# A change to a kernel

A Trainium2 kernel in raw Bass for eight cores. Each change is traced through the code before it is run; then its result is given, and at the end why.

## The reference

~~~python
import jax, jax.numpy as jnp
from jax import lax
import numpy as np
D_MODEL = 2048
BATCH = 4
SEQ = 4096
DEPTH = 1
POOL_WIDTH = D_MODEL // 2
POOL_WINDOWS = (2, 4, 8, 16)
N_POOL_GROUPS = len(POOL_WINDOWS)
POOL_GROUP = POOL_WIDTH // N_POOL_GROUPS
CONV_WIDTH = D_MODEL // 2
CONV_KERNEL = 31
D_FF = ((8 * D_MODEL // 3 + 255) // 256) * 256
N_BRANCHES = 2
IN_WIDTH = POOL_WIDTH + 2 * CONV_WIDTH + N_BRANCHES * D_MODEL
FFN_RESIDUAL_WEIGHT = 0.5
EPS = 1e-6
kernel_name = "gated_pool_conformer_macaron_block"
def rmsnorm(x, g):
    xf = x.astype(jnp.float32)
    y = xf * lax.rsqrt(jnp.mean(xf * xf, axis=-1, keepdims=True) + EPS)
    return (y * g.astype(jnp.float32)).astype(x.dtype)
def layernorm(x, g, b):
    xf = x.astype(jnp.float32)
    mu = jnp.mean(xf, axis=-1, keepdims=True)
    var = jnp.mean(jnp.square(xf - mu), axis=-1, keepdims=True)
    y = (xf - mu) * lax.rsqrt(var + EPS)
    return (y * g.astype(jnp.float32) + b.astype(jnp.float32)).astype(x.dtype)
def swiglu_ffn(h, w_in, w_out):
    gate, up = jnp.split(h @ w_in, 2, axis=-1)
    return (jax.nn.silu(gate) * up) @ w_out
def causal_multiscale_pool(u):
    S = u.shape[1]
    uf = u.astype(jnp.float32)
    cs = jnp.pad(jnp.cumsum(uf, axis=1), ((0, 0), (1, 0), (0, 0)))
    t = jnp.arange(S)
    outs = []
    for g, w in enumerate(POOL_WINDOWS):
        sl = slice(g * POOL_GROUP, (g + 1) * POOL_GROUP)
        lo = jnp.maximum(t + 1 - w, 0)
        window_sum = cs[:, 1:, sl] - jnp.take(cs[:, :, sl], lo, axis=1)
        count = jnp.minimum(t + 1, w).astype(jnp.float32)[None, :, None]
        outs.append(window_sum / count - uf[..., sl])
    return jnp.stack(outs, axis=2).astype(u.dtype)
def causal_depthwise_conv(u, k, b):
    C = u.shape[-1]
    y = lax.conv_general_dilated(
        u, k.reshape(CONV_KERNEL, 1, C).astype(u.dtype),
        window_strides=(1,), padding=[(CONV_KERNEL - 1, 0)],
        dimension_numbers=("NWC", "WIO", "NWC"), feature_group_count=C)
    return y + b
def mixer_block(h, w_in, b_in, pool_w_grp, pool_scale, pool_w_proj,
                conv_dw, conv_b, conv_ln_g, conv_ln_b, conv_w_proj, w_out):
    B, S, _ = h.shape
    z = h @ w_in + b_in
    u_pool = z[..., :POOL_WIDTH]
    u_conv = z[..., POOL_WIDTH:POOL_WIDTH + 2 * CONV_WIDTH]
    g_logits = z[..., POOL_WIDTH + 2 * CONV_WIDTH:]
    pooled = causal_multiscale_pool(u_pool)
    mixed = jnp.einsum("bsgc,gcd->bsgd", pooled, pool_w_grp).reshape(B, S, POOL_WIDTH)
    a = (mixed * pool_scale) @ pool_w_proj
    glu = u_conv[..., :CONV_WIDTH] * jax.nn.sigmoid(u_conv[..., CONV_WIDTH:])
    c = causal_depthwise_conv(glu, conv_dw, conv_b)
    c = jax.nn.silu(layernorm(c, conv_ln_g, conv_ln_b))
    bb = c @ conv_w_proj
    g_a, g_b = jnp.split(g_logits, N_BRANCHES, axis=-1)
    merged = jax.nn.sigmoid(g_a) * a + jax.nn.sigmoid(g_b) * bb
    return merged @ w_out
def setup_inputs(seed: int = 0) -> dict:
    key = jax.random.key(seed)
    ks = jax.random.split(key, 24)
    f32 = jnp.float32
    def nrm(k, shape, fan_in, scale=1.0):
        return (jax.random.normal(k, shape, f32) * (scale * fan_in ** -0.5)).astype(f32)
    def gain(k, shape):
        return (1.0 + 0.02 * jax.random.normal(k, shape, f32)).astype(f32)
    L = DEPTH
    return {
        "x": jax.random.normal(ks[0], (BATCH, SEQ, D_MODEL), f32),
        "ffn1_norm": gain(ks[1], (L, D_MODEL)),
        "ffn1_w_in": nrm(ks[2], (L, D_MODEL, 2 * D_FF), D_MODEL),
        "ffn1_w_out": nrm(ks[3], (L, D_FF, D_MODEL), D_FF),
        "mix_norm": gain(ks[4], (L, D_MODEL)),
        "w_in": nrm(ks[5], (L, D_MODEL, IN_WIDTH), D_MODEL),
        "b_in": (0.02 * jax.random.normal(ks[6], (L, IN_WIDTH), f32)).astype(f32),
        "pool_w_grp": nrm(ks[7], (L, N_POOL_GROUPS, POOL_GROUP, POOL_GROUP), POOL_GROUP),
        "pool_scale": gain(ks[8], (L, POOL_WIDTH)),
        "pool_w_proj": nrm(ks[9], (L, POOL_WIDTH, D_MODEL), POOL_WIDTH),
        "conv_dw": nrm(ks[10], (L, CONV_KERNEL, CONV_WIDTH), CONV_KERNEL),
        "conv_b": (0.02 * jax.random.normal(ks[11], (L, CONV_WIDTH), f32)).astype(f32),
        "conv_ln_g": gain(ks[12], (L, CONV_WIDTH)),
        "conv_ln_b": (0.02 * jax.random.normal(ks[13], (L, CONV_WIDTH), f32)).astype(f32),
        "conv_w_proj": nrm(ks[14], (L, CONV_WIDTH, D_MODEL), CONV_WIDTH),
        "w_out": nrm(ks[15], (L, D_MODEL, D_MODEL), D_MODEL),
        "ffn2_norm": gain(ks[16], (L, D_MODEL)),
        "ffn2_w_in": nrm(ks[17], (L, D_MODEL, 2 * D_FF), D_MODEL),
        "ffn2_w_out": nrm(ks[18], (L, D_FF, D_MODEL), D_FF),
        "final_norm": gain(ks[19], (D_MODEL,)),
    }
def reference(x, ffn1_norm, ffn1_w_in, ffn1_w_out, mix_norm, w_in, b_in,
              pool_w_grp, pool_scale, pool_w_proj, conv_dw, conv_b, conv_ln_g, conv_ln_b,
              conv_w_proj, w_out, ffn2_norm, ffn2_w_in, ffn2_w_out, final_norm):
    for l in range(DEPTH):
        x = x + FFN_RESIDUAL_WEIGHT * swiglu_ffn(rmsnorm(x, ffn1_norm[l]), ffn1_w_in[l], ffn1_w_out[l])
        x = x + mixer_block(rmsnorm(x, mix_norm[l]), w_in[l], b_in[l],
                            pool_w_grp[l], pool_scale[l], pool_w_proj[l],
                            conv_dw[l], conv_b[l], conv_ln_g[l], conv_ln_b[l],
                            conv_w_proj[l], w_out[l])
        x = x + FFN_RESIDUAL_WEIGHT * swiglu_ffn(rmsnorm(x, ffn2_norm[l]), ffn2_w_in[l], ffn2_w_out[l])
    return rmsnorm(x, final_norm)
~~~

## The kernel

This version passes the check below. Parts that the changes do not touch are left out, as marked.

~~~python
from collections import deque
from contextlib import ExitStack
import numpy as np
import concourse.bass as bass
import concourse.mybir as mybir
from concourse.bass_utils import run_bass_kernel_spmd
F32 = mybir.dt.float32
BF16 = mybir.dt.bfloat16
F16 = mybir.dt.float16
AF = mybir.ActivationFunctionType
ALU = mybir.AluOpType
D = 2048
DFF = 5632
NKD = D // 128
# ... lines 15 to 17 left out
HALO = 32
TB = 1024
TA = TB + HALO
CHUNKS = (7, 7, 8)
CBASE = (0, 14, 28)
POOLW = 1024
CONVW = 1024
# ... lines 25 to 29 left out
PE, ACT, DVE, POOL, SP = "tensor", "scalar", "vector", "gpsimd", "sync"
ENGS = (PE, ACT, DVE, POOL, SP)
C_N1 = 0
# ... lines 33 to 36 left out
C_PSC = C_BIN + INW // 128
# ... lines 38 to 46 left out
YA0 = 59136
# ... lines 48 to 54 left out
THA0 = 163360
# ... lines 56 to 58 left out
class Buf:
    __slots__ = ("name", "w", "r", "alias")
    def __init__(self, name):
        self.name = name
        self.w = None
        self.r = []
        self.alias = ()
class Prog:
    def __init__(self, nc, stack):
        self.nc = nc
        self.stack = stack
        self.q = {e: [] for e in ENGS}
        self.sems = {}
        self.cnt = {}
        self.seen = {e: {} for e in ENGS}
        for e in ENGS:
            self.newsem(e)
    def newsem(self, key):
        self.sems[key] = self.stack.enter_context(self.nc.semaphore("s_" + str(key)))
        self.cnt[key] = 0
        return key
# ... lines 80 to 107 left out
    def op(self, eng, fn, reads=(), writes=(), semkey=None, incval=1):
        waits = self._deps(eng, reads, writes)
        key = semkey if semkey is not None else eng
        self.cnt[key] += incval
        tok = (key, self.cnt[key], eng)
        sems = self.sems
        sem = sems[key]
        def emit(e, waits=waits, fn=fn, sem=sem, incval=incval):
            for k, v in waits:
                e.wait_ge(sems[k], v)
            fn(e).then_inc(sem, incval)
        self.q[eng].append(emit)
        for b in writes:
            b.w = tok
            b.r = []
        for b in reads:
            b.r.append(tok)
        return tok
# ... lines 126 to 144 left out
    def __init__(self, ap, bufs):
        self.ap, self.bufs = ap, bufs
class Weights:
    def __init__(self, P, raw, dr, plan, staged):
        self.P, self.raw, self.dr = P, raw, dr
        self.plan = plan
        self.staged = staged
        self.asked = []
        self.units = []
        self.pos = 0
        self.ends = []
        self.freed = 0
        self.half = [Buf(f"raw{i}") for i in range(2 * NRAW)]
        self.semk = {e: [P.newsem(f"raw{e}{i}") for i in range(2 * NRAW)] for e in (POOL, SP)}
    def fits(self, key):
        size = 2 if key[0].startswith("ffn") else 1
        lo = self.pos + (self.pos % size)
        old = self.ends[self.freed - 1] if self.freed else 0
        return lo + size - old <= 2 * NRAW, lo, size
    def send(self, key):
        name, idx = key
        _, lo, size = self.fits(key)
# ... lines 167 to 169 left out
        src = self.dr[name][idx]
        n = src.shape[-1]
        dst = self.raw[:, 2048 * h:2048 * h + n]
        bufs = self.half[h:h + size]
        if name in self.staged:
            assert self.staged[name][idx].w is not None
            self.P.op(SP, lambda e: e.dma_start(out=dst, in_=src), reads=[self.staged[name][idx]], writes=bufs,
                      semkey=self.semk[SP][h], incval=16)
        else:
            self.P.op(POOL, lambda e: e.dma_start(out=dst, in_=src), writes=bufs, semkey=self.semk[POOL][h],
                      incval=16)
# ... lines 181 to 199 left out
def emit_program(nc, st, dr, plan):
    P = Prog(nc, st)
    def sb(name, shape, dt):
        return st.enter_context(nc.sbuf_tensor(name, shape, dt))
    BIG = sb("BIG", [128, BIGB // 4], F32)
    CST = sb("CST", [128, NCST], F32)
    ONES = sb("ONES", [128, 128], F32)
    RS = [sb("RSA", [128, TA], F32), sb("RSB", [128, TB], F32)]
    LNT = sb("LNT", [128, TB], F32)
# ... lines 209 to 213 left out
    def region(name, lo, nbytes):
        assert lo + nbytes <= BIGB, name
        b = Buf(name)
        marks.append((lo, lo + nbytes, b))
        return b
    def view(lo, shape, dt):
        n = int(np.prod(shape))
        sz = 4 if dt is F32 else 2
        ap = BIG[:, lo // 4:(lo + n * sz) // 4]
        if dt is not F32:
            ap = ap.bitcast(dt)
        if len(shape) == 1:
            return ap
        if len(shape) == 2:
            return ap.rearrange("p (a b) -> p a b", b=shape[1])
        if len(shape) == 3:
            return ap.rearrange("p (a b c) -> p a b c", b=shape[1], c=shape[2])
        return ap.rearrange("p (a b c d) -> p a b c d", b=shape[1], c=shape[2], d=shape[3])
    class Half:
        pass
    HA, HB, HC = Half(), Half(), Half()
    HA.i, HA.T, HA.w, HA.np, HA.off = 0, TA, TA // 4, 2, HALO
# ... lines 236 to 238 left out
    class Forms:
        def __init__(self, name, lo, w, np_):
            self.w = w
            v = view(lo, (8, np_, 7 * w), BF16).rearrange("p k n (f w) -> p k n f w", w=w)
            self.v = [v[:, :, p] for p in range(np_)]
            self.b = [[[region(f"{name}{p}_{k}_{g}", lo + ((k * np_ + p) * 7 + a) * w * 2, (z - a) * w * 2)
                        for g, (a, z) in enumerate(FG)] for k in range(8)] for p in range(np_)]
# ... lines 246 to 249 left out
    HFA = Forms("HFA", XA0, HA.w, 2)
    HIA = Forms("HIA", YA0, HA.w, 2)
    FX = Forms("FX", XB0, HB.w, 1)
    FY = Forms("FY", YB0, HB.w, 1)
    class Tile4:
        def __init__(self, name, lo, w):
            self.t = view(lo, (4, w), F32)
            self.b = [region(f"{name}q{i}", lo + i * w * 4, w * 4) for i in range(4)]
            self.w = w
            self.sem = P.newsem(name)
            self.sem2 = P.newsem(name + "g")
        def rows(self):
            return self.t.rearrange("p (m n) w -> p m (n w)", m=2)
    UTA = [Tile4(f"uta{i}", UTA0 + i * 16 * HA.w, HA.w) for i in range(8)]
    UTB = [Tile4(f"utb{i}", UTB0 + i * 16 * HB.w, HB.w) for i in range(4)]
    XTA = [Tile4(f"xta{i}", XA0 + 33792 + i * 16 * HA.w, HA.w) for i in range(4)]
    XTX = [Tile4(f"xtx{i}", XB0 + i * 8192, HB.w) for i in range(7)]
    XTY = Tile4("xty", YB0 + 49152, HB.w)
    class Sums:
        def __init__(self, name, lo):
            self.rs = view(lo, (2, 1024), F16)
            self.es = view(lo + 4096, (2, 1024), F16)
            self.d = view(lo + 8192, (1024,), F16)
            self.b = [region(f"{name}{q}", lo + 4096 * q, 4096 if q < 2 else 2048) for q in range(3)]
    SMA = Sums("sma", SMA0)
    SMB = Sums("smb", SMB0)
    class Temp:
        def __init__(self, name, lo, w):
            self.t = view(lo, (2, w), BF16)
            self.b = region(name, lo, 4 * w)
    THA = Temp("tha", THA0, HA.w)
    THB = Temp("thb", THB0, HB.w)
    class Row:
        def __init__(self, name, lo, n, dt=F32, m=1):
            sz = 4 if dt is F32 else 2
            self.t = view(lo, (n,) if m == 1 else (m, n), dt)
            self.b = region(name, lo, m * n * sz)
            self.sem = P.newsem(name)
            self.n = n
# ... lines 289 to 294 left out
    ROWP = [Row(f"rowp{i}", o + 8192 * i, TB, F32, 2) for i in range(2)]
# ... lines 296 to 299 left out
    PT = [PT0, PT1]
    GO = [UU, PT0, PT1]
# ... lines 302 to 308 left out
    LNX = [Row(f"lnx{i}", XB0 + 49152 + 4096 * i, TB) for i in range(2)]
# ... lines 310 to 312 left out
    b_HPB = [region(f"hpb{k}", YB0 + 16384 + k * TB * 2, TB * 2) for k in range(NKD)]
    class Mix:
        pass
    MXS = [Mix(), Mix()]
    for S, mx in enumerate(MXS):
        lo = (XB0 + 33792, YB0)[S]
        mx.MX = view(lo, (8, TB), BF16)
        mx.b_MX = [region(f"mx{S}_{j}", lo + j * TB * 2, TB * 2) for j in range(8)]
        lo = (XB0 + 33792 + 16384, YB0 + 49152)[S]
        mx.PLD = view(lo, (2, TB), BF16)
        mx.b_P = [region(f"pld{S}_{j}", lo + j * TB * 2, TB * 2) for j in range(2)]
        lo = (XB0 + 32768, YB0 + 7168)[S]
        mx.CN = view(lo, (8, TB), BF16)
        mx.b_CN = [region(f"cn{S}_{j}", lo + j * TB * 2, TB * 2) for j in range(8)]
        lo = (XB0, YB0 + 7168 + 16384)[S]
# ... lines 328 to 336 stand in the diff
    for a in range(n):
        lo, hi, _ = marks[order[a]]
        for c in range(a + 1, n):
            l2, h2, b2 = marks[order[c]]
            if l2 >= hi:
                break
            al[order[a]].append(b2)
            al[order[c]].append(marks[order[a]][2])
    for i in range(n):
# ... lines 346 to 355 stand in the diff
    b_LNT = Buf("LNT")
    b_CST = Buf("CST")
    b_ONES = Buf("ONES")
# ... lines 359 to 365 stand in the diff
    b_GD = [[Buf(f"gd{S}_{j}") for j in range(8)] for S in range(2)]
    b_CD = [[Buf(f"cd{S}_{j}") for j in range(8)] for S in range(2)]
    b_CND = [Buf(f"cnd{j}") for j in range(8)]
    s_cn = [P.newsem(f"cn{q}") for q in range(4)]
    b_SD = [[Buf(f"sd{S}_{j}") for j in range(NKD)] for S in range(2)]
    b_MD = [[Buf(f"md{S}_{j}") for j in range(NKD)] for S in range(2)]
    state = {"bank": 0, "tmp": 0, "stg": 0, "pe": 0.0, "dve": 0.0, "ut": 0, "mix": 0, "set": 0, "bg": 0.0, "slow": 0.0, "gate": "bg", "ffn": False, "cg2": False}
    inline = [False, False]
    normed = [False, False]
    bg = deque()
    slow = deque()
    timed = []
    held = set()
    pending = set()
# ... lines 380 to 385 stand in the diff
            i = (i + 1) % NBANK
        state["bank"] = (i + 1) % NBANK
        if hold:
            held.add(i)
        return i
    def rot(key, lst):
        i = state[key] % len(lst)
        state[key] += 1
        return lst[i]
    def cst(c):
        return CST[:, c:c + 1]
    def vec(cost, fn, reads, writes):
        state["dve"] = max(state["dve"], state["pe"] - 3.0) + cost
        P.op(DVE, fn, reads=reads, writes=writes)
    def vt(cost, out, in0, in1, op, reads, writes):
        vec(cost, lambda e: e.tensor_tensor(out=out, in0=in0, in1=in1, op=op), reads, writes)
# ... lines 402 to 404 left out
    def c1(n):
        return n / 960.0 + 0.16
    def c2(n):
        return n / 1920.0 + 0.1
    def act(out, in_, func, reads, writes, **kw):
        P.op(ACT, lambda e: e.activation(out=out, in_=in_, func=func, **kw), reads=reads, writes=writes)
    def pool_tt(out, in0, in1, op, reads, writes):
        P.op(POOL, lambda e: e.tensor_tensor(out=out, in0=in0, in1=in1, op=op), reads=reads, writes=writes)
    def dma(out, in_, reads, writes, sem):
        P.op(SP, lambda e: e.dma_start(out=out, in_=in_), reads=reads, writes=writes, semkey=sem, incval=16)
# ... lines 415 to 417 left out
                if q and state[gate] <= state["pe"]:
                    state["gate"] = gate
                    q.popleft()()
                    break
            else:
                break
    def flush(q):
        while q or timed:
            while q:
                q.popleft()()
            if timed:
                timed.pop(0)[1]()
    def stage():
        if to_stage:
            nm, i = to_stage.popleft()
# ... lines 433 to 444 stand in the diff
    def idle(us):
        state[state["gate"]] = max(state["dve"], state["pe"]) + us
    def run_timed(key=None):
        while timed and (timed[0][0] <= state["pe"] or key in pending):
            timed.pop(0)[1]()
        while deferred and deferred[0][0] not in pending:
            _, bank, fn = deferred.popleft()
            held.discard(bank)
            fn()
    def evac(key, bank, fn):
        if deferred or key in pending:
            held.add(bank)
            deferred.append((key, bank, fn))
        else:
# ... lines 459 to 468 left out
        P.op(PE, fn, reads=reads, writes=[b_bank[bank]])
# ... lines 470 to 472 left out
    def ones_sum(rhs, rbufs, bank, w, start, stop):
        P.op(PE, lambda e: e.matmul(bk(bank, w), ONES[:], rhs, start=start, stop=stop),
             reads=rbufs + [b_ONES], writes=[b_bank[bank]])
        state["pe"] += 4 * w / 2400.0
    def rstd(bank, h, t0, w):
        rs = RS[h][:, t0:t0 + w]
        act(rs, bk(bank, w), AF.Sqrt, [b_bank[bank], b_CST], [b_RS[h]], bias=cst(C_EPS))
        vec(w * 6 / 960.0, lambda e: e.reciprocal(out=rs, in_=rs), [b_RS[h]], [b_RS[h]])
    def all_stats(h, T):
        bks = []
        for t0, w in groups(T):
            bks.append(nbank(True))
            ones_sum(RS[h][:, t0:t0 + w], [b_RS[h]], bks[-1], w, True, True)
        for (t0, w), bank in zip(groups(T), bks):
            rstd(bank, h, t0, w)
            held.discard(bank)
# ... lines 489 to 496 left out
                then()
        later(us, fin)
    PRODUCTS = ((("raw", 0), 3), (("raw", 3), 2), (("d", 0), 6), (("rs", 1), 0), (("rs", 0), 1), (("es", 0), 4),
                (("es", 1), 5))
    def make_sums(ws, sm, nk, part):
        L = nk * 128
        rq = ws.ap.rearrange("p (q l) -> p q l", q=4)
        rb = ws.bufs
        if part == 0:
            vt(c2(L), sm.d[:, 0:L], rq[:, 0, :], rq[:, 3, :], ALU.add, rb, [sm.b[2]])
        elif part == 1:
            vt(c2(2 * L), sm.rs[:, :, 0:L], rq[:, 0::2, :], rq[:, 1::2, :], ALU.add, rb, [sm.b[0]])
        else:
            vt(c2(2 * L), sm.es[:, :, 0:L], rq[:, 2:0:-1, :], rq[:, 0::3, :], ALU.subtract, rb, [sm.b[1]])
# ... lines 511 to 517 stand in the diff
        for p in range(len(tiles)):
            lo = 4 * state["set"]
            state["set"] ^= 1
            G, H, V, U = range(lo, lo + 4)
            held.update((G, H, V, U))
            t, tb = tiles[p].t, tiles[p].b
            for step, ((kind, a), f) in enumerate(PRODUCTS):
                if kind == "raw":
                    A, rb = rawv[:, a, :], ws.bufs
                elif kind == "rs":
                    A, rb = sm.rs[:, a, :], sm.b[0:1]
                elif kind == "es":
                    A, rb = sm.es[:, a, :], sm.b[1:2]
                else:
                    A, rb = sm.d, sm.b[2:3]
                def part(B, A, f, ks, start, stop):
# ... lines 534 to 544 stand in the diff
                    act(bk(V, w), bk(G, w), AF.Copy, [b_bank[G]], [b_bank[V]])
                elif step == 1:
                    act(t[:, 0, :], bk(U, w), AF.Copy, [b_bank[U]], [tb[0]])
                elif step == 2:
                    act(bk(H, w), bk(G, w), AF.Copy, [b_bank[G]], [b_bank[H]])
                    while late:
                        late.popleft()()
                elif step == 4:
                    act(t[:, 1:3, :], PSUM[:, V:V + 2, 0:w], AF.Copy, [b_bank[V], b_bank[U]], tb[1:3])
                    vt(c1(2 * w), t[:, 3::-3, :], t[:, 0, :].unsqueeze(1).to_broadcast([128, 2, w]), t[:, 2:0:-1, :],
                       ALU.subtract, tb[0:3], [tb[0], tb[3]])
                elif step == 6:
                    vt(c1(2 * w), t[:, 0::3, :], PSUM[:, G:G + 2, 0:w], t[:, 0::3, :], ALU.add,
                       [b_bank[G], b_bank[H], tb[0], tb[3]], [tb[0], tb[3]])
                    held.difference_update((G, H, V, U))
                if step > 2 and late4:
                    late4.popleft()()
                if mid is not None:
# ... lines 563 to 578 stand in the diff
            self.sm = SMA if A else SMB
            self.th = THA if A else THB
            self.ut = UTA if A else UTB
            self.n = 0
            self.sets = []
            for c, np_ in enumerate(CHUNKS):
                for i in range(np_):
# ... lines 586 to 595 stand in the diff
                self.slot[n] = W.get(name, idx)
        def next_sums(self, part):
            n = self.n + 1
            if n >= len(self.sets) or n == self.stop:
                return
            self.fetch(n)
            make_sums(self.slot[n], self.sm, self.sets[n][2], part)
        def first_sums(self):
            n = self.n
# ... lines 605 to 611 stand in the diff
            W.release()
        def arm(self):
            arm(self.hf, self.slot[self.n])
        def chunk_in(self, c, lo=0, hi=None):
            h, ut = self.h, self.ut
            w = h.w
            if c == 0:
# ... lines 619 to 652 stand in the diff
            return d[:, :, m, p * 2 * h.w:(p + 1) * 2 * h.w], [b_D[nm][h.i][m + 8 * a][p] for a in range(2)]
        def chunk_out(self, c, un=None, homes=None, stats=True):
# ... lines 655 to 689 stand in the diff
                    late4.extend(work if m < 7 else work[2:] + work[:2])
                def gain(p, a, m, t):
                    k = m + 8 * a
                    H, b_H = ((HPA, b_HPA), (HPB, b_HPB))[h.i]
                    act(H[:, k, p * 2 * w:(p + 1) * 2 * w], t.rows()[:, a, :], AF.Copy,
                        t.b[2 * a:2 * a + 2] + [b_CST], [b_H[k]], scale=cst(un + k))
                def square(p, a, m, t, x):
                    rows, xr = t.rows()[:, a, :], x.rows()[:, a, :]
                    bt, bx = t.b[2 * a:2 * a + 2], x.b[2 * a:2 * a + 2]
                    act(xr, rows, AF.Square, bt, bx)
                    rs = RS[h.i][:, p * 2 * w:(p + 1) * 2 * w]
                    if m == 0 and a == 0:
                        vec(c2(2 * w), lambda e: e.tensor_copy(out=rs, in_=xr), bx, [b_RS[h.i]])
                    else:
# ... lines 704 to 720 stand in the diff
        th = THA if forms is HFA else THB
        v, b = forms.v[p], forms.b[p][k]
        for kk, half, out, ob in ((0, 0, v[:, k, 0, :], b[0]), (1, 1, v[:, k, 1, :], b[0]),
                                  (0, 1, th.t[:, 0, :], th.b), (1, 0, th.t[:, 1, :], th.b)):
            vs(c1(w), out, rows[kk][:, half * w:(half + 1) * w], cst(cg + k + 8 * kk),
               RS[h][:, t0 + half * w:t0 + (half + 1) * w], ALU.mult, ALU.mult,
               rbufs + [b_RS[h], b_CST], [ob])
        make_forms(forms, k, p, th)
    def pair_rows(nm, h, k):
        return dr[nm + "AB"[h]].rearrange("q (a m) t -> q a m t", a=2)[:, :, k, :]
    def pair_load(nm, h, k, tiles):
        r = tiles[k % 2]
        dma(r.t, pair_rows(nm, h, k), [b_D[nm][h][k + 8 * a][p] for a in range(2) for p in range(2)], [r.b], r.sem)
    def prep_stats(nm, h):
        def use(k):
            r = ROWP[k % 2]
            act(r.t, r.t, AF.Square, [r.b], [r.b])
            for a in range(2):
                rs, x = RS[h][:, 0:TB], r.t[:, a, :]
# ... lines 740 to 743 left out
        for k in range(10):
            def step(k=k):
# ... lines 746 to 753 left out
    def prep_forms(nm, h, cg, forms, tiles=None, pace=0.0):
        tiles = tiles or ROWP
        for k in range(10):
            def step(k=k):
# ... lines 758 to 764 left out
    LNV = ((CG.t[:, 0:TB], CG.b, CG.sem), (CC.t, CC.b, CC.sem))
    def conv_bg(S):
        cur = {}
        def load(j):
# ... lines 769 to 772 left out
            if S == 0:
                dma(t.t, dr["GD0"][j], bufs, [t.b], t.sem)
            else:
                dma(t.t[:, 0:HALO], dr["GD0"][j][:, TB:TA], bufs, [t.b], t.sem)
                dma(t.t[:, HALO:HALO + TB], dr["GD1"][j], bufs, [t.b], t.sem)
        def tap(j, t):
# ... lines 779 to 786 left out
            src = g.t[:, 2 + t:2 + t + TB]
# ... lines 788 to 797 left out
        def done(j):
            dma(dr["CD"][S, j], CC.t, [CC.b], [b_CD[S][j]], CC.sem)
# ... lines 800 to 811 left out
        def square_add(c, cb, sq, sb_):
            mu, q = RS[S][:, 0:TB], LNT[:]
            def add(acc, ab, src, b):
# ... lines 815 to 819 left out
            def first():
# ... lines 821 to 831 left out
        def again(n=0):
            if n < len(missed):
                t, b, sem = LNV[n % 2]
                dma(t, dr["CD"][S, missed[n]], [b_CD[S][missed[n]]], [b], sem)
                slow.appendleft(lambda: again(n + 1))
            if n:
                t, b, _ = LNV[(n - 1) % 2]
# ... lines 839 to 868 left out
    def ln_bg(S):
        mx = MXS[S]
        tiles = LNV if S else [(r.t, r.b, r.sem) for r in LNX]
        todo = slow if S else bg
        mu, q = RS[S][:, 0:TB], LNT[:]
        def load(j):
            t, b, sem = tiles[j % 2]
            dma(t, dr["CD"][S, j], [b_CD[S][j]], [b], sem)
# ... lines 877 to 880 left out
        def put(j):
# ... lines 882 to 884 left out
            else:
                act(CNT.t, t, AF.Silu, [b, b_CST], [CNT.b], bias=cst(C_LNB + j), scale=cst(C_LNG + j))
                dma(dr["CN"][:, j, :], CNT.t, [CNT.b], [b_CND[j]], CNT.sem)
# ... lines 888 to 907 left out
    def proj(ws, m, h, hb, t0, w, nk=NKD, kw=128):
# ... lines 909 to 918 left out
    def sig(bank, w, S, t0, c, un, out=None, ob=None):
        src, sbf = mul_rs(bank, w, S, t0) if un else (bk(bank, w), b_bank[bank])
# ... lines 921 to 925 left out
        act(out, src, AF.Sigmoid, [sbf, b_CST], [ob], bias=cst(c))
        return out, ob
    def mix_a(S, un, hook=None):
# ... lines 929 to 931 left out
        T = (TA, TB)[S]
# ... lines 933 to 937 left out
        for j in range(8):
# ... lines 939 to 972 left out
            dma(dr[f"GD{S}"][j], go.t[:, lo:lo + T], [go.b], [b_GD[S][j]], go.sem)
# ... lines 974 to 1003 left out
        def u_block(b, m):
# ... lines 1005 to 1010 left out
            for t0, w in gs:
                bank = proj(wu, 0, H, b_H, t0, w)
                src, sbf = mul_rs(bank, w, S, t0) if un else (bk(bank, w), b_bank[bank])
# ... lines 1014 to 1021 left out
        def store(st_, nm, bufs, j):
            dma(dr[nm][S, j], st_.t, [st_.b], [bufs[S][j]], st_.sem)
        def gate_m(j):
            ws = W.get("w_in", (POOLW + 2 * CONVW + D) // 128 + j)
# ... lines 1026 to 1032 left out
        def grp(gi, ws):
            for m in range(2):
                j = 2 * gi + m
                for _, r0 in rg:
                    bank = proj(ws, m, mx.PLD, mx.b_P, r0, 512, 2, 256)
                    act(mx.MX[:, j, r0:r0 + 512], bk(bank, 512), AF.Copy, [b_bank[bank], b_CST], [mx.b_MX[j]],
                        scale=cst(C_PSC + j))
# ... lines 1040 to 1077 left out
    def mix_b(S):
# ... lines 1079 to 1082 left out
        def staged(j):
            out = []
            for q, (nm, bufs) in enumerate((("SD", b_SD), ("MD", b_MD))):
                t = STGB[(2 * j + q) % 6]
                dma(t.t, dr[nm][S, j], [bufs[S][j]], [t.b], t.sem)
# ... lines 1088 to 1090 left out
        for cb in range(8):
            ws = W.get("conv_w_proj", cb)
# ... lines 1093 to 1105 left out
        def load(j):
            t = MR[j % 4]
            dma(t.t, x1[:, j, off:off + TB], b_D["X1"][S][j], [t.b], t.sem)
            return t
        rows = {j: load(j) for j in range(2)}
        for j in range(NKD):
            ws = W.get("w_out", j)
# ... lines 1113 to 1115 left out
            bks = [nbank(True) for _ in range(2)]
            cuts = [(0, NKD - 2), (NKD - 2, NKD)] if j == 0 else [(0, NKD)]
# ... lines 1118 to 1128 left out
            dma(dr["X2" + "AB"[S]][:, j, :], r.t, [r.b], b_D["X2"][S][j], r.sem)
            rs = RS[S][:, 0:TB]
# ... lines 1131 to 1136 left out
    class _V:
        def __init__(self, r):
            self.t, self.b, self.sem = r.t[:, 0:TB], r.b, r.sem
    MR2 = [_V(CG), _V(CC)]
    def final_bg(h):
        x2, rs = dr["X2" + "AB"[h]], RS[h][:, 0:TB]
        def load(k):
            r = MR2[k % 2]
            dma(r.t, x2[:, k, :], b_D["X2"][h][k], [r.b], r.sem)
        def square(k):
            r = MR2[k % 2]
            act(r.t, r.t, AF.Square, [r.b], [r.b])
        def acc(k):
            r = MR2[k % 2]
            if k == 0:
                vec(c2(TB), lambda e: e.tensor_copy(out=rs, in_=r.t), [r.b], [b_RS[h]])
            else:
                vt(c1(TB), rs, rs, r.t, ALU.add, [r.b, b_RS[h]], [b_RS[h]])
        def norm(k):
            r = MR2[k % 2]
            vs(c1(TB), r.t, r.t, cst(C_NF + k), rs, ALU.mult, ALU.mult, [r.b, b_RS[h], b_CST], [r.b])
            dma(dr["out" + "AB"[h]][:, k, :], r.t, [r.b], b_D["out"][h][k], r.sem)
        def step1(k):
            if k >= 2:
                acc(k - 2)
            if k < NKD:
# ... lines 1163 to 1175 stand in the diff
        for k in range(NKD + 2):
# ... lines 1177 to 1199 stand in the diff
        F.chunk_out(c, un=C_N2)
    stats_later(0, TA, 2.0)
    prep_stats("x", 1)
    prep_forms("x", 1, C_N1, FY)
    conv_last = mix_a(0, True)
    flush(bg)
    inline[0] = state["ffn"] = True
    conv_last()
    F = Ffn("ffn1", HB, FY, FX, "x", "X1")
    F.first_sums()
    for c in range(3):
        state["ffn"] = c < 2
        F.chunk_in(c)
        F.chunk_out(c, un=C_N2)
    flush(bg)
# ... lines 1215 to 1225 left out
    F = Ffn("ffn2", HC, FX, FY, "X2", "X2")
# ... lines 1227 to 1232 left out
    F.stop = F.n + 2
# ... lines 1234 to 1241 left out
    F.chunk_out(2, stats=False)
    flush(bg)
    final_bg(0)
    F = Ffn("ffn2", HB, FX, FY, "X2", "X2")
# ... lines 1246 to 1249 left out
        F.chunk_out(c, homes=homes)
    flush(bg)
    all_stats(1, TB)
    for m in range(8):
        for a in range(2):
            t = homes[m]
            rows, bt = t.rows()[:, a, :], t.b[2 * a:2 * a + 2]
            k = m + 8 * a
            vs(c1(TB), rows, rows, cst(C_NF + k), RS[1][:, 0:TB], ALU.mult, ALU.mult, bt + [b_RS[1], b_CST], bt)
            dma(dr["outB"][:, k, :], rows, bt, b_D["out"][1][k], t.sem)
    P.wait_for(SP, [b for h in b_D["out"] for row in h for b in row])
# ... lines 1261 to 1267 left out
def build_nc(plan):
    nc = bass.Bass("TRN2", target_bir_lowering=False)
    dr = {}
    def din(name, shape):
        dr[name] = nc.dram_tensor(name, list(shape), F32, kind="ExternalInput").ap()
    def dint(name, shape, dt=F32):
        dr[name] = nc.dram_tensor(name, list(shape), dt, kind="Internal").ap()
# ... lines 1275 to 1277 left out
    for nm, (n, c) in SHAPES.items():
        din(nm, (n, 128, c))
    for nm in ("ffn1_w_out", "ffn2_w_out"):
        parts = []
        for c, np_ in enumerate(CHUNKS):
            din(f"{nm}{c}", (8, 128, 4 * np_ * 128))
            parts += [dr[f"{nm}{c}"][m] for m in range(8)]
        dr[nm] = parts
        dr[nm[0:4] + "_o16"] = []
        for c, np_ in enumerate(CHUNKS):
# ... lines 1288 to 1297 left out
    for nm in ("SD", "MD"):
        dint(nm, (2, NKD, 128, TB), BF16)
    for h in "AB":
        dr["out" + h] = nc.dram_tensor("out" + h, [128, NKD, TB], F32, kind="ExternalOutput").ap()
    with ExitStack() as st:
        asked = emit_program(nc, st, dr, plan)
# ... lines 1304 to 1336 left out
def make_in_maps(inp):
# ... lines 1338 to 1340 left out
    for nm in ("ffn1", "ffn2"):
        win = np.asarray(inp[nm + "_w_in"], np.float32).reshape(D, 2 * DFF)
        wout = np.asarray(inp[nm + "_w_out"], np.float32).reshape(DFF, D)
        mp = []
        for c, np_ in enumerate(CHUNKS):
# ... lines 1346 to 1365 left out
        b, hf = divmod(c, 2)
# ... lines 1367 to 1376 left out
    hf = c % 2
# ... lines 1378 to 1382 left out
        _, plan = build_nc(None)
# ... lines 1384 to 1392 left out
~~~

## The check

Each version is built for the chip and then run in the instruction-level simulator with its race detector on. The run must end, and the outputs must be finite and agree with the reference within bounds. A version can fail by a data race, a semaphore race, a deadlock, NaN or inf, wrong values, a read of memory that it has not written, or a refusal by the build. The simulator fills memory that was never written with NaN and refuses most reads of bytes that still belong to an earlier tile. The race detector takes semaphore waits and drains, with what follows from them, as order. Queue order serves between TensorE's matmuls and transposes, except in the row-tile case below; on another engine it does not order a compute instruction's write after an earlier compute instruction's read, whatever the distance. It also counts as data races, when nothing orders them, two engines on one PSUM bank and 32-partition quadrant, reads included; two matmuls from different row tiles of one tiling mode into one bank and quadrant; and two Pool instructions in which different Q7 cores both read or both write the same 16 partitions, the cores being counted from each operand's start partition. A wait on an engine's compute instruction covers its earlier compute instructions. Most reads of SBUF or PSUM bytes last written under another tensor's name are refused, padding included.

## Change 1, to the kernel above

~~~diff
--- before.py
+++ after.py
@@ -328,9 +328,11 @@
         mx.MG = view(lo, (NKD, TB), BF16)
         mx.b_MG = [[region(f"mg{S}_{j}_{s}", lo + (j * 2 + s) * TB, TB) for s in range(2)] for j in range(NKD)]
         mx.H, mx.b_H = ((HPA, b_HPA), (HPB, b_HPB))[S]
-    X0 = [view(YA0 + p * 33792, (NKD, 528), F32) for p in range(2)]
-    b_X0 = [[region(f"x0{p}_{k}", YA0 + p * 33792 + k * 2112, 2112) for k in range(NKD)] for p in range(2)]
-    SQ = [Row(f"sq{i}", YA0 + 67584 + i * 2112, 528) for i in range(6)]
+    X0, b_X0 = {}, {}
+    for n, (p, k) in enumerate((p, k) for p in range(2) for k in range(7 + (p == 0))):
+        lo = YA0 + 4224 * n if n < 14 else THA0 + 4 * HA.w
+        X0[p, k] = view(lo, (2, 528), F32)
+        b_X0[p, k] = [region(f"x0{p}_{k}{a}", lo + 2112 * a, 2112) for a in range(2)]
     n = len(marks)
     order = sorted(range(n), key=lambda i: marks[i][0])
     al = [[] for _ in range(n)]
@@ -346,10 +348,7 @@
         marks[i][2].alias = tuple(al[i])
     b_stage = {nm: [Buf(f"{nm}_{i}") for i in range(24)] for nm in ("ffn1_o16", "ffn2_o16")}
     W = Weights(P, raw, dr, plan, b_stage)
-    to_stage = deque([("ffn1", c * 8 + m) for c in (1, 2, 0) for m in range(8)]
-                     + [("ffn2", i) for i in range(24)])
-    s_ax = [P.newsem(f"ax{i}") for i in range(4)]
-    b_ax = [Buf(f"ax{i}") for i in range(4)]
+    to_stage = deque([(nm, i) for nm in ("ffn1", "ffn2") for i in range(24)])
     s_st = [P.newsem(f"st{i}") for i in range(6)]
     b_st = [Buf(f"st{i}") for i in range(6)]
     b_RS = [Buf("RSA"), Buf("RSB")]
@@ -359,7 +358,7 @@
     b_UH = [Buf(f"UH{j}") for j in range(8)]
     b_bank = [Buf(f"bank{i}") for i in range(NBANK)]
     s_c = P.newsem("cload")
-    s_x0 = [P.newsem(f"x0{p}{q}") for p in range(2) for q in range(2)]
+    s_x0 = [P.newsem(f"x0{q}") for q in range(17)]
     b_D = {}
     for nm in ("x", "X1", "X2", "out"):
         b_D[nm] = [[[Buf(f"{nm}{h}_{j}_{p}") for p in range(2)] for j in range(NKD)] for h in range(2)]
@@ -380,6 +379,7 @@
     deferred = deque()
     late = deque()
     late4 = deque()
+    each = deque()
     def nbank(hold=False):
         i = state["bank"]
         while i in held:
@@ -433,12 +433,6 @@
             q = len(to_stage) % 6
             P.op(POOL, lambda e: e.dma_start(out=dr[nm + "_o16"][i], in_=dr[nm + "_w_out"][i]),
                  writes=[b_stage[nm + "_o16"][i], b_st[q]], semkey=s_st[q], incval=16)
-    def add_x(h, q):
-        nm = "AB"[h]
-        P.op(POOL, lambda e: e.dma_start(out=dr["X1" + nm][:, 2 * q:2 * q + 2, :], in_=dr["x" + nm][:, 2 * q:2 * q + 2, :],
-                                         accum_op=ALU.add, max_dma_last_dim=4 * TA),
-             writes=[b for k in (2 * q, 2 * q + 1) for b in b_D["X1"][h][k]] + [b_ax[q % 4]], semkey=s_ax[q % 4],
-             incval=16)
     def later(us, fn):
         timed.append((state["pe"] + us, fn))
         timed.sort(key=lambda x: x[0])
@@ -511,7 +505,7 @@
     def arm(forms, ws):
         for B in (1, 2, 5, 6):
             mms(B, forms.w, [(ws.ap[:, 0:128], forms.rhs(3, 0, 0))], ws.bufs + [forms.buf(3, 0, 0)], True, True)
-    def seven(ws, sm, nk, forms, tiles, nxt, mid=None, first=False):
+    def seven(ws, sm, nk, forms, tiles, nxt, mid=None, first=None):
         L = nk * 128
         w = forms.w
         rawv = ws.ap.rearrange("p (q l) -> p q l", q=4)
@@ -534,11 +528,13 @@
                     mms(B, w, [(A[:, k * 128:(k + 1) * 128], forms.rhs(f, k, p)) for k in ks],
                         rb + [forms.buf(f, k, p) for k in ks], start, stop)
                 B = (G, U, G, U, V, H, G)[step]
-                if first and p == 0 and step == 0:
-                    part(G, rawv[:, 0, :], 3, range(nk - 1), True, False)
-                    part(U, rawv[:, 3, :], 2, range(nk - 1), True, False)
-                if first and p == 0 and step < 2:
-                    part(B, A, f, range(nk - 1, nk), False, True)
+                cuts = () if first is None or p > 0 and len(first) == 1 else first
+                if step == 0:
+                    for n, (lo_, hi_) in enumerate(cuts):
+                        part(G, rawv[:, 0, :], 3, range(lo_, hi_), n == 0, False)
+                        part(U, rawv[:, 3, :], 2, range(lo_, hi_), n == 0, False)
+                if cuts and step < 2:
+                    part(B, A, f, range(cuts[-1][1], nk), False, True)
                 else:
                     part(B, A, f, range(nk), step < 2, True)
                 if step == 0:
@@ -563,16 +559,24 @@
                     mid(step, p)
                 if nxt is not None and p == len(tiles) - 1 and step in (2, 4, 6):
                     nxt(step // 2 - 1)
+                if each:
+                    each.popleft()()
                 run_bg()
-    def make_forms(forms, k, p, th):
+    def make_forms(forms, k, p, th=None):
         v, b = forms.v[p], forms.b[p][k]
         w = forms.w
         s = v[:, k, 0:2, :]
-        vt(c2(2 * w), v[:, k, 2:4, :], th.t[:, ::-1, :], s, ALU.subtract, [b[0], th.b], [b[1]])
+        x, bx = (v[:, k, 4:6, :], b[2]) if th is None else (th.t, th.b)
+        vt(c2(2 * w), v[:, k, 2:4, :], x[:, ::-1, :], s, ALU.subtract, [b[0], bx], [b[1]])
         vt(c2(w), v[:, k, 6, :], v[:, k, 0, :], v[:, k, 1, :], ALU.add, [b[0]], [b[3]])
-        vt(c2(2 * w), v[:, k, 4:6, :], s, th.t, ALU.add, [b[0], th.b], [b[2]])
+        vt(c2(2 * w), v[:, k, 4:6, :], s, x, ALU.add, [b[0], bx], [b[2]])
+    def late_all():
+        while late:
+            late.popleft()()
     class Ffn:
-        def __init__(self, nm, h, hf, hid, src, dst):
+        def __init__(self, nm, h, hf, hid, src, dst, un=False):
+            self.un = un
+            self.hold = None
             win, self.h, self.hf, self.hid = nm + "_w_in", h, hf, hid
             self.src, self.dst = src, dst
             A = h is HA
@@ -586,10 +590,10 @@
                     for gu in range(2):
                         self.sets.append((win, 2 * (CBASE[c] // 2 + i) + gu, 8))
                 for m in range(8):
-                    wout = nm + ("_w_out" if src == "x" and A and c == 0 else "_o16")
-                    self.sets.append((wout, c * 8 + m, np_))
+                    self.sets.append((nm + "_o16", c * 8 + m, np_))
             self.slot = {}
             self.stop = None
+            self.first = None
         def fetch(self, n):
             if n < len(self.sets) and n not in self.slot:
                 name, idx, nk = self.sets[n]
@@ -605,7 +609,7 @@
             self.fetch(n)
             for part in range(3):
                 make_sums(self.slot[n], self.sm, self.sets[n][2], part)
-        def run_set(self, forms, tiles, mid=None, first=False):
+        def run_set(self, forms, tiles, mid=None, first=None):
             n = self.n
             seven(self.slot[n], self.sm, self.sets[n][2], forms, tiles, self.next_sums, mid, first)
             self.n += 1
@@ -619,34 +623,46 @@
                 self.arm()
             for i in range(lo, CHUNKS[c] if hi is None else hi):
                 tg = [rot("ut", ut) for _ in range(h.np)]
-                def gate_mid(step, p):
-                    t, tb = tg[p].t, tg[p].b
-                    if step == 6:
-                        late.append(lambda: act(t[:, 1:3, :], t[:, 1:3, :], AF.Silu, tb[1:3], tb[1:3]))
-                        late.append(lambda: act(t[:, 0::3, :], t[:, 0::3, :], AF.Silu, tb[0::3], tb[0::3]))
-                self.run_set(self.hf, tg, gate_mid)
+                def scale(p, t):
+                    rs = RS[h.i][:, p * 2 * w:(p + 1) * 2 * w]
+                    vt(c1(4 * w), t.rows(), t.rows(), rs.unsqueeze(1).to_broadcast([128, 2, 2 * w]), ALU.mult,
+                       t.b + [b_RS[h.i]], t.b)
+                def silu(t):
+                    late.append(lambda: act(t.t[:, 1:3, :], t.t[:, 1:3, :], AF.Silu, t.b[1:3], t.b[1:3]))
+                    late.append(lambda: act(t.t[:, 0::3, :], t.t[:, 0::3, :], AF.Silu, t.b[0::3], t.b[0::3]))
+                def gate_mid(step, p, tg=tg):
+                    if step == 6 and self.hold is None:
+                        if self.un:
+                            scale(p, tg[p])
+                        silu(tg[p])
+                self.run_set(self.hf, tg, gate_mid, self.first)
+                self.first = None
                 tu = [rot("ut", ut) for _ in range(h.np)]
                 while i == 7 and state["cg2"]:
                     slow.popleft()()
-                def up_mid(step, p):
+                def product(p, part, i=i, tg=tg, tu=tu):
                     g, u, th = tg[p], tu[p], self.th
-                    if step == 4:
+                    if part == 0:
                         vs(c1(2 * w), th.t, u.t[:, 1:3, :], 0.5, g.t[:, 1:3, :], ALU.mult, ALU.mult,
                            u.b[1:3] + g.b[1:3], [th.b])
-                    elif step == 6:
+                    else:
                         vs(c1(2 * w), self.hid.v[p][:, i, 0:2, :], u.t[:, 0::3, :], 0.5, g.t[:, 0::3, :],
                            ALU.mult, ALU.mult, u.b[0::3] + g.b[0::3], [self.hid.b[p][i][0]])
                         make_forms(self.hid, i, p, th)
+                def up_mid(step, p, tg=tg, product=product):
+                    if self.hold is not None:
+                        if step == 6:
+                            self.hold += [lambda: scale(p, tg[p]), lambda: silu(tg[p]), late_all,
+                                          lambda: scale(p, tg[p]), lambda: product(p, 0), lambda: product(p, 1)]
+                    elif step == 3 and self.un:
+                        scale(p, tg[p])
+                    elif step == 4 or step == 6:
+                        product(p, step // 2 - 2)
                 self.run_set(self.hf, tu, up_mid)
                 stage()
-                if c == 1 and self.src == "x":
-                    add_x(self.h.i, i)
-                    if i == CHUNKS[1] - 1:
-                        add_x(self.h.i, i + 1)
             while len(to_stage) % 8:
                 stage()
-            while late:
-                late.popleft()()
+            late_all()
         def xrows(self, nm, m, p):
             h = self.h
             d = dr[nm + "AB"[h.i]].rearrange("q (a m) t -> q a m t", a=2)
@@ -655,35 +671,42 @@
             h, ut = self.h, self.ut
             w, np_ = h.w, h.np
             full = c == len(CHUNKS) - 1 and stats
-            add = c > 0 or self.src == self.dst
-            cts = [ut[i * np_:(i + 1) * np_] for i in range(4)]
-            xts = []
+            plus = c == 0 and self.src != self.dst
+            np_n = CHUNKS[c]
+            g = [ut[i * np_:(i + 1) * np_] for i in range(4)]
+            xts, cts = [], [g[i] for i in (2, 3, 0, 1)]
+            after = 2
             if homes is not None:
                 cts, xts = [[t] for t in homes], [[t] for t in ut[1:4]]
             elif full and h is HA:
-                xts, cts = [XTA[0:2], XTA[2:4], cts[3]], cts[0:3]
+                xts, cts = [XTA[0:2], XTA[2:4], g[3]], g[0:3]
             elif full:
-                xts, cts = [[XTY], cts[3]], cts[0:3]
-            def load_x(m):
-                for p in range(np_):
-                    t = xts[m % len(xts)][p]
-                    ap, db = self.xrows(self.dst, m, p)
-                    dma(t.rows(), ap, db, t.b, t.sem)
+                xts, cts = [[XTY], g[3]], g[0:3]
+            elif plus:
+                xts, cts, after = [g[3]], [g[2], g[0], g[1]], 1
+            elif c == 2:
+                cts, after = g, 0
+            def load_x(m, p):
+                t = xts[m % len(xts)][p]
+                ap, db = self.xrows(self.src if plus else self.dst, m, p)
+                dma(t.rows(), ap, db, t.b, t.sem)
             def put(m, p, t):
                 ap, db = self.xrows(self.dst, m, p)
-                if full or not add:
+                if full or plus:
                     dma(ap, t.rows(), t.b, db, t.sem)
                 else:
                     P.op(POOL, lambda e: e.dma_start(out=ap, in_=t.rows(), accum_op=ALU.add),
                          reads=t.b, writes=db, semkey=t.sem2, incval=16)
-            if full:
-                load_x(0)
+            for p in range(np_ if xts else 0):
+                load_x(0, p)
             for m in range(8):
                 tc = cts[m % len(cts)]
-                xm = xts[m % len(xts)] if full else None
+                xm = xts[m % len(xts)] if xts else None
                 def fin(p, m=m, tc=tc, xm=xm):
                     t, x = tc[p], xm[p]
                     vt(c1(4 * w), t.rows(), t.rows(), x.rows(), ALU.add, t.b + x.b, t.b)
+                    if plus:
+                        return
                     work = [lambda a=a: square(p, a, m, t, x) for a in range(2)]
                     if un is not None:
                         work += [lambda a=a: gain(p, a, m, t) for a in range(2)]
@@ -704,17 +727,20 @@
                         vt(c1(2 * w), rs, rs, xr, ALU.add, bx + [b_RS[h.i]], [b_RS[h.i]])
                 def mid(step, p, fin=fin, m=m):
                     if full and step == (5 if len(xts) == 2 else 3) and p == np_ - 1 and m < 7:
-                        load_x(m + 1)
+                        for q in range(np_):
+                            load_x(m + 1, q)
                     if step == 6:
-                        if full:
+                        if xts:
                             fin(p)
+                        if plus and m < 7:
+                            load_x(m + 1, p)
                         if homes is None:
                             put(m, p, tc[p])
-                self.run_set(self.hid, tc, mid, m == 0)
+                self.run_set(self.hid, tc, mid, [(0, np_n - 1)] if m == 0 else None)
             for q in (late, late4):
                 while q:
                     q.popleft()()
-            state["ut"] = 0
+            state["ut"] = after * np_
     def norm_forms(forms, k, p, rows, rbufs, cg, h):
         w = forms.w
         t0 = p * 2 * w
@@ -1163,13 +1189,13 @@
                 load(k)
             if k >= 1 and k <= NKD:
                 square(k - 1)
-            idle(7.0)
+            idle(12.0)
         def step2(k):
             if k >= 2:
                 norm(k - 2)
             if k < NKD:
                 load(k)
-            idle(7.0)
+            idle(12.0)
         for k in range(NKD + 2):
             bg.append(lambda k=k: step1(k))
         bg.append(lambda: all_stats(h, TB))
@@ -1177,23 +1203,49 @@
             bg.append(lambda k=k: step2(k))
     dma(CST[:], dr["cst"], [], [b_CST], s_c)
     P.op(DVE, lambda e: e.memset(ONES[:], 1.0 / D), writes=[b_ONES])
+    X0[1, 7] = None
+    x_rows = {}
     for p in range(2):
-        for q in range(2):
-            dma(X0[p][:, 8 * q:8 * q + 8, :], dr["xA"][:, 8 * q:8 * q + 8, p * 528:(p + 1) * 528], [],
-                b_X0[p][8 * q:8 * q + 8], s_x0[2 * p + q])
-    F = Ffn("ffn1", HA, HFA, HIA, "x", "X1")
+        for k in range(8):
+            src = pair_rows("x", 0, k)[:, :, p * 528:(p + 1) * 528]
+            if X0[p, k] is None:
+                for a, (t, b) in enumerate(((LNT, b_LNT), (RS[1], b_RS[1]))):
+                    dma(t[:, 0:528], src[:, a, :], [], [b], s_x0[15 + a])
+                x_rows[p, k] = [(LNT[:, 0:528], b_LNT), (RS[1][:, 0:528], b_RS[1])]
+            else:
+                dma(X0[p, k], src, [], b_X0[p, k], s_x0[8 * p + k])
+                x_rows[p, k] = [(X0[p, k][:, a, :], b_X0[p, k][a]) for a in range(2)]
+    F = Ffn("ffn1", HA, HFA, HIA, "x", "X1", un=True)
+    F.fetch(0)
+    def start_forms(p, k):
+        w = HA.w
+        v, b = HFA.v[p][:, k], HFA.b[p][k]
+        (xa, ba), (xb, bb) = ((x.rearrange("q (n w) -> q n w", w=w), bx) for x, bx in x_rows[p, k])
+        act(v[:, 0:5:4, :], xa, AF.Copy, [ba, b_CST], [b[0], b[2]], scale=cst(C_N1 + k))
+        vec(c2(2 * w), lambda e: e.tensor_scalar(out=v[:, 1:6:4, :], in0=xb[:, ::-1, :], scalar1=cst(C_N1 + k + 8),
+                                                 scalar2=None, op0=ALU.mult), [bb, b_CST], [b[0], b[2]])
+        make_forms(HFA, k, p)
+    def start_square(p, k, a):
+        x, b = x_rows[p, k][a]
+        rs = RS[0][:, p * 528:(p + 1) * 528]
+        act(x, x, AF.Square, [b], [b])
+        if k == 0 and a == 0:
+            vec(c2(528), lambda e: e.tensor_copy(out=rs, in_=x), [b], [b_RS[0]])
+        else:
+            vt(c1(528), rs, rs, x, ALU.add, [b, b_RS[0]], [b_RS[0]])
+    for k in range(8):
+        start_forms(0, k)
     F.first_sums()
-    for p in range(2):
-        bks = [nbank() for _ in range(2)]
-        for k in range(NKD):
-            t = SQ[(p * NKD + k) % 6]
-            act(t.t, X0[p][:, k, :], AF.Square, [b_X0[p][k]], [t.b])
-            for s in range(2):
-                ones_sum(t.t[:, s * 264:(s + 1) * 264], [t.b], bks[s], 264, k == 0, k == NKD - 1)
-        for s in range(2):
-            rstd(bks[s], 0, p * 528 + s * 264, 264)
-        for k in range(8):
-            norm_forms(HFA, k, p, [X0[p][:, k, :], X0[p][:, k + 8, :]], [b_X0[p][k], b_X0[p][k + 8]], C_N1, 0)
+    start_forms(1, 0)
+    F.first = [(k, k + 1) for k in range(7)]
+    each.extend([lambda k=k: start_forms(1, k) for k in range(1, 8)])
+    F.hold = []
+    def go():
+        all_stats(0, TA)
+        held_back, F.hold = F.hold, None
+        each.extendleft(held_back[::-1])
+    each.extend([lambda p=p, k=k, a=a: start_square(p, k, a) for p in range(2) for k in range(8) for a in range(2)])
+    each.extend([lambda: None] * 3 + [go])
     state["pe"] = state["dve"]
     for c in range(3):
         F.chunk_in(c)
~~~

### Trace

1. The diff, hunk by hunk.
   - X0 becomes fifteen two-row pieces of 4224 bytes, and SQ goes.
   - `to_stage` is reordered, and `s_ax` and `b_ax` go.
   - `s_x0` grows to 17 semaphores, and the queue `each` is new.
   - `add_x` goes.
   - `seven` takes a list of cuts and pops `each` once a step.
   - `make_forms` may work in place.
   - `Ffn` gains `un`, `hold` and `first`, and every output weight is now `_o16`.
   - `chunk_in` gains `scale`, `silu`, `product` and held work.
   - `chunk_out` adds x in chunk 0 and rotates tiles.
   - `idle` is 12.0.
   - The opening builds forms from unnormalised x and queues squares and `go`.

2. X0 space. HA.w is 1056/4 = 264. HIA takes 8·2·7·264·2 = 59136 bytes from YA0, and fourteen pieces take 14·4224 = 59136, the same span. Piece 14 starts at THA0 + 1056 = 164416, just past THA (4·264 bytes), and ends at 168640. Each piece has regions in `marks`, so overlaps become aliases, and `region` asserts the limit. (1,7) goes to LNT and RS[1], 528 of 1024 columns, under their own Bufs.

3. Opening DMA. `s_x0[8 * p + k]` reaches 14 and `s_x0[15 + a]` gives 15 and 16, so each semaphore has one DMA of 16. The Trainium skill says only the full 16 shows that the data landed. One transfer per semaphore leaves no increment to confuse.

4. Is the in-place form right? The old code put row 0 half 0 in form 0, row 1 half 1 in form 1, row 0 half 1 in th 0 and row 1 half 0 in th 1. The new ACT copy writes forms 0 and 4 from row 0; the DVE op with `::-1` writes forms 1 and 5 from row 1 as half 1, half 0. So forms 4:6 hold exactly th. `make_forms` reads them for 2:4 and then overwrites them elementwise, with b[0] and b[2] declared. It closes.

5. Cuts. With `F.first` = (0,1)..(6,7), step 0 runs k = 0..6 for banks G and U with start only at n = 0, then k = 7 on G with stop; step 1 finishes U with k = 7. G and U are different banks. For p = 1 the list has length 7, so the cuts apply again. `start_forms(1, 0)` comes before the loop and (1,1)..(1,7) are the first seven pops, at p = 0 steps 0 to 6, before p = 1 reads. It closes.

6. Staging. `_o16` index m of chunk 0 is staged after pair m, that is after set 2m+1, and is used at set 14+m. m = 6 is staged after set 13 and used at set 20; m = 7 follows from the `% 8` loop. NRAW and the prefetch lines are left out; by the printed order each use comes at least seven sets after its staging. The `send` assert needs only that order.

7. `chunk_out` chunk 0. x loads into g[3], `fin` adds it, the next load follows, and `put` stores on the tile's own `sem`. Chunk 1 accumulates through POOL on `sem2` with `writes=db`, which carries the wait on the store. The skill demands that wait for an accumulating DMA. It closes, and removing `add_x` loses no addend.

8. Scaling in ordinary pairs. At gate step 6, `scale` multiplies g by rs and `silu` queues two ACT calls in `late`. Those for p = 0 drain at gate p = 1 step 2; those for p = 1 drain at up p = 0 step 2. At up step 3 g is multiplied by rs again, which supplies the factor u needs: u·rs·silu(g·rs). Step 4 and step 6 form the products. Correct when gate step 6 ran with `hold` None.

9. When does `hold` become None? Count `each`: seven `start_forms`, 2·8·2 = 32 squares, three empty lambdas, then `go`, so `go` is pop 43. `PRODUCTS` has seven entries, HA.np is 2, and the pop is inside the step loop after `mid`, so each set pops 14.
   - Set 0 (pair 0 gate): pops 1–14.
   - Set 1 (pair 0 up): pops 15–28.
   - Set 2 (pair 1 gate): pops 29–42.
   - Pop 43 falls in set 3 (pair 1 up), p = 0, step 0.

10. Pair 0 under hold. Gate step 6 does nothing; up step 6 appends scale, silu, `late_all`, scale and both products for each p, twelve lambdas. `go` puts them at the front, and pops 44–55 run them in set 3. Tiles 0–3 are next reused by pair 2, from set 4 on. RS[0] is complete before `rstd`, and the 32 squares precede it. Pair 0 is correct.

11. Pair 1, tiles 4–7. Does its gate get `silu`? In set 2, step 6 is pop 35 for p = 0 and pop 42 for p = 1. `mid` runs before the pop, and both see `self.hold` as a list, so `if step == 6 and self.hold is None` fails. No scale and no silu is queued, and `gate_mid` appends nothing to `hold`.

12. Then set 3, p = 0, step 0: `up_mid` does nothing useful, and the pop runs `go`, `held_back, F.hold = F.hold, None`. The list holds pair 0 only. At step 3 `hold` is None, so `elif step == 3 and self.un` scales g once; steps 4 and 6 run `product`. p = 1 goes the same way. The held branch, which would have queued silu for pair 1, is never taken for it.

13. Could silu arrive otherwise? `late` receives only what `silu` appends, and its callers are `gate_mid` and the held list. Neither covers pair 1. So hidden slot i = 1 of chunk 0 in half A holds 0.5·u·g·rs, with g linear, instead of the silu product with both factors.

14. Size. That is one pair of 22, for every time column of half A, on every core. Since silu(g) differs from g by g·sigmoid(−g), of the order of the value itself, the ffn1 sum is off by roughly sqrt(1/22), about a fifth of its size. All values stay finite, and every byte read was written.

15. Other places. `all_stats` in `go` holds extra banks during set 3 p = 0, whose own four are held; the other four are free and TA gives about three groups. `scale` reads b_RS[0] and chunk 2 rewrites RS[0] later, through the same Buf. `tensor_scalar` and the ACT copy use SBUF operands legal for their engines. No race or build fault shows in the printed lines.

16. Weighing: the missing activation on pair 1 follows from counts alone on every schedule, and no wait is missing there because the operation was never issued. The forecast is a run that ends with finite outputs outside the bounds.

Verdict before the run: it gives wrong values (chance of passing: 6 in 100).

### Result

The version gave wrong values.

~~~text
output 0 (4, 4096, 2048): relative error 5.596e-02 (under 2e-2 is asked for); farthest at (1, 2729, 244): 0.5731427073478699 for 0.08400102704763412
~~~

## Trying a fix

Step 11 found it: relative error 5.596e-02 is pair 1 without silu; position 2729 is local column 681 of half A. `go` must fire after set 1's last `mid` and before set 2's first step 6, pops 28–34. Pairing the squares makes that possible and keeps held products off `self.th`.

~~~diff
--- before.py
+++ after.py
@@ -1245,6 +1245,6 @@
         held_back, F.hold = F.hold, None
         each.extendleft(held_back[::-1])
-    each.extend([lambda p=p, k=k, a=a: start_square(p, k, a) for p in range(2) for k in range(8) for a in range(2)])
-    each.extend([lambda: None] * 3 + [go])
+    each.extend([lambda p=p, k=k: [start_square(p, k, a) for a in range(2)] for p in range(2) for k in range(8)])
+    each.extend([lambda: None] * 4 + [go])
     state["pe"] = state["dve"]
     for c in range(3):
~~~

Seven forms, sixteen squares and four blanks put `go` at pop 28, after pair 0's last append; the held work takes pops 29–40, all in set 2. Pair 1's gate then sees `hold` None. This also closes a hidden overwrite: in set 3, pops 48 and 54 rewrote `th` between pair 1's two product parts. Set 2 has no products. At pop 28 the set's banks are released. Left-out lines remain the risk. Chance of passing: 88 in 100.

The patched version passed the check.

The run confirms that `go` at pop 28, after 7 + 16 + 4 entries, removes the wrong values; no chip ran it. The patch cures both faults by timing. "Set 2 has no products" means none of pair 1's own, since pair 0's held products run there. Nor does the patch keep "held products off `self.th`": they still write and read it, at pops 33, 34, 39 and 40, but no longer between pair 1's two product parts. The error of 5.596e-02 is not "pair 1 without silu" alone, since the `th` overwrite was in the same run; the runs do not separate the two. It gives up one square per step and later statistics; a changed entry count could reopen the fault. The pairing and the extra blank were not tested apart.

## Why change 1 failed

The rule comes from the code's own pop order: a flag that chooses between immediate and held work has to keep one value from a pair's first gate step 6 to its last up step 6.

Before the change every gate queued its Silu at step 6 without condition, and no held product existed that could come between the write and the read of `self.th`. That second fault has its own rule: no other write may come between a shared temporary's write and the last read meant for it. Declared buffers order such accesses legally, so no race is reported.

The code alone decides both. A chip runs the same program, so it would be harmed too (not run).

The trace in hindsight. The forecast was right. Steps 9, 11 and 12 decided it; pops 43, 35 and 42 recount correctly.

Step 13 is false in part: "hidden slot i = 1 of chunk 0 in half A holds 0.5·u·g·rs". Only forms 0, 1 and 6 do; forms 2 to 5 are built with pair 0's `th`. Step 14 counts only the missing Silu and so leaves that out.

The patched version does not have the `th` mix-up, since pair 0's held work ends at pop 40, before pair 1's up set. The finite error settles that nothing earlier stopped the run. Step 6 rested on left-out prefetch lines, and step 15 on the unprinted group and bank counts.

To carry over. When work is deferred by a flag that a queued callback clears, count the pops to see inside which unit the flag flips, and check that every stage of that unit takes the same branch. Also check that the replayed work does not overwrite a shared temporary between its write and its read.
